# A change to a kernel

A Trainium2 kernel in raw Bass. Each change is traced through the code before it is run; then its result is given, and at the end why.

## The inputs

From the reference program:

~~~python
D_MODEL = 1024
BATCH = 1
SEQ = 512
DEPTH = 2
N_MIXERS = 2
N_SSD_LAYERS = (DEPTH + 1) // 2
N_DSA_LAYERS = DEPTH // 2
EPS = 1e-6
SSD_EXPAND = 2
SSD_D_INNER = SSD_EXPAND * D_MODEL
SSD_HEAD_DIM = 64
SSD_HEADS = SSD_D_INNER // SSD_HEAD_DIM
SSD_GROUPS = 8
SSD_HEADS_PER_GROUP = SSD_HEADS // SSD_GROUPS
SSD_STATE = 128
SSD_CONV = 4
SSD_CHUNK = 128
SSD_GN = SSD_GROUPS * SSD_STATE
SSD_CONV_DIM = SSD_D_INNER + 2 * SSD_GN
SSD_PROJ = SSD_D_INNER + SSD_CONV_DIM + SSD_HEADS
ATT_HEADS = 16
ATT_KV_HEADS = 4
ATT_Q_PER_KV = ATT_HEADS // ATT_KV_HEADS
ATT_HEAD_DIM = 64
IDX_HEADS = 8
IDX_HEAD_DIM = 64
TOPK_MAX = 256
Q_BLOCK = 128
DSA_Q_END = ATT_HEADS * ATT_HEAD_DIM
DSA_K_END = DSA_Q_END + ATT_KV_HEADS * ATT_HEAD_DIM
DSA_V_END = DSA_K_END + ATT_KV_HEADS * ATT_HEAD_DIM
DSA_QI_END = DSA_V_END + IDX_HEADS * IDX_HEAD_DIM
DSA_KI_END = DSA_QI_END + IDX_HEAD_DIM
DSA_PROJ = DSA_KI_END + IDX_HEADS
MOE_GROUPS = 4
MOE_EXPERTS_PER_GROUP = 4
MOE_TOPK = 2
~~~

The reference program's inputs, by name, type and shape:

~~~text
x: float32 [1, 512, 1024]
c: float32 [1, 1024]
ada_w: float32 [2, 1024, 6144]
ada_b: float32 [2, 6144]
norm_mix: float32 [2, 1024]
norm_ffn: float32 [2, 1024]
ssd_w_in: float32 [1, 1024, 6176]
ssd_conv_w: float32 [1, 4, 4096]
ssd_conv_b: float32 [1, 4096]
ssd_dt_bias: float32 [1, 32]
ssd_a_log: float32 [1, 32]
ssd_d: float32 [1, 32]
ssd_norm: float32 [1, 2048]
ssd_w_out: float32 [1, 2048, 1024]
dsa_w_in: float32 [1, 1024, 2120]
dsa_q_norm: float32 [1, 64]
dsa_k_norm: float32 [1, 64]
dsa_w_out: float32 [1, 1024, 1024]
moe_w_group: float32 [2, 1024, 4]
moe_b_group: float32 [2, 4]
moe_w_expert: float32 [2, 1024, 16]
moe_b_expert: float32 [2, 16]
moe_w1: float32 [2, 16, 1024, 256]
moe_w3: float32 [2, 16, 1024, 256]
moe_w2: float32 [2, 16, 256, 1024]
~~~

## The kernel

This version passes the check below. Parts that the changes do not touch are left out, as marked.

~~~python
from contextlib import ExitStack
import numpy as np
import concourse.bass as bass
from concourse import mybir
F32 = mybir.dt.float32
I32 = mybir.dt.int32
ALU = mybir.AluOpType
ACT = mybir.ActivationFunctionType
AX = mybir.AxisListType
P = 128
D = 1024
SEQ = 512
NT = SEQ // P
KD = D // P
# ... lines 15 to 18 left out
G = 8
HEADS = 32
HD = 64
# ... lines 22 to 34 left out
OFF_QI, OFF_KI, OFF_WI = 1536, 2048, 2112
NG, EG = 4, 4
NE = NG * EG
FH = 256
HALF = P // 2
NP = NE // 2
OVER = 2 * SEQ // (HALF + 1)
NB = NP + OVER
OVER_AT = tuple(range(HALF, SEQ, P))
ADA_SLOT = KD * D
EXPERT_SLOT = KD * 2 * FH + 2 * D
PER_USE = {
    "n_sq": NT, "n_rs": 1, "n_xn": NT, "n_col": 1, "n_tr": KD, "n_ev0": KD // 2, "n_ev1": KD // 2,
# ... lines 48 to 58 stand in the diff
def build(nc, t):
    with ExitStack() as ctx:
        def sb(name, shape, dt=F32):
# ... lines 62 to 74 stand in the diff
            return not isinstance(value, int) or value > 0
        def chunks_before(u):
            tt, kv = u // 4, u % 4
            return 4 * (tt * (tt + 1) // 2) + kv * (tt + 1) + u // 2
        def xo_bank(tt, hh):
# ... lines 80 to 91 stand in the diff
        ident = sb("ident", [P, P])
        upto = sb("upto", [P, P])
        after = sb("after", [P, P])
        before = sb("before", [P, P])
# ... lines 96 to 113 left out
        work = sb("work", [P, 18944])
        class Carve:
            def __init__(self):
                self.at = 0
            def __call__(self, *shape, dt=F32):
# ... lines 119 to 125 left out
                    v = v.rearrange("p (a b) -> p a b", b=shape[1])
                if len(shape) == 3:
# ... lines 128 to 134 stand in the diff
        cv = Carve()
        yT = cv(CT, SEQ)
        zs = [cv(NT, GC) for _ in range(2)]
        upad_at = cv.at
# ... lines 139 to 156 left out
        xbcT = [xn_flat[:, i * 2048:(i + 1) * 2048].rearrange("p (a b) -> p a b", b=SEQ) for i in range(2)]
        mv = Carve()
        xg = [mv(D) for _ in range(2)]
        xgT = [mv(KD, P) for _ in range(2)]
# ... lines 161 to 167 stand in the diff
        lg = mv(NT, NG + NE)
        gsh, cand, goh, ein, oh1, oh2, m4 = (mv(NT, 4) for _ in range(7))
        prod = mv(NT, NE)
        picked = [mv(2, NT, NE) for _ in range(3)]
        M = mv(2, NT, NE)
        MM, rank, toff = (mv(NT, NE) for _ in range(3))
        g1, g2, g3, wc1, wc2, mx1, mx2 = (mv(NT) for _ in range(7))
        tot, over, cumi, base2 = (mv(NE) for _ in range(4))
        past = mv(NT, NE)
# ... lines 177 to 188 stand in the diff
        qT = av(8, SEQ)
        kT = av(KVH, SEQ)
        qiT = av(4, SEQ)
        kiT = av(SEQ)
# ... lines 193 to 204 left out
        nmx, rinv = av(4, 4), av(QH)
        rsum = av(2, QH)
# ... lines 207 to 214 stand in the diff
        late_sum = [zs[1].rearrange("p a b -> p (a b)"), work[:, upad_at:upad_at + D]]
        wq = [ada_buf[:, i * 4096:(i + 1) * 4096].rearrange("p (k f) -> p k f", k=KD) for i in range(2)]
        wkv = wts[:, 0:4096].rearrange("p (k f) -> p k f", k=KD)
        wqi = wts[:, 4096:8192].rearrange("p (k f) -> p k f", k=KD)
# ... lines 219 to 221 left out
        dsa_in = t["dsa_w_in"][0].rearrange("(p k) n -> p k n", k=KD)
# ... lines 223 to 228 left out
        def overflow(eng, l):
            eng.wait_ge(sem(f"over_ids.{l}"), count(f"over_ids.{l}", 1))
# ... lines 231 to 241 stand in the diff
            def load_ada(i, buf, s):
                sp.dma_start(buf, ada_d[i // 6, i % 6]).then_inc(s, 16)
            def load_group(g, par):
                s = sem(f"group_w{par}")
                for dst, col, n in ((0, OFF_X, GC), (GC, OFF_B, NS), (GC + NS, OFF_C, NS), (GC + 2 * NS, OFF_Z, GC)):
                    sp.dma_start(gw[par][:, :, dst:dst + n], w_in[:, :, bass.DynSlice(g * n + col, n)]).then_inc(s, 16)
# ... lines 248 to 264 left out
            def load_expert(l, e, s):
                for i, w in enumerate(("moe_w1", "moe_w3")):
                    src = t[w][l].rearrange("e (p k) f -> e p k f", k=KD)[bass.DynSlice(e, 1)].rearrange("o p k f -> (o p) k f")
                    sp.dma_start(w13[s][:, i], src).then_inc(sem(f"exp13_{s}.{l}"), 16)
            def load_w2(l, e, s):
                src = t["moe_w2"][l].rearrange("e (p k) n -> e p k n", k=2)[bass.DynSlice(e, 1)].rearrange("o p k n -> (o p) k n")
                sp.dma_start(w2s[s], src).then_inc(sem(f"exp2_{s}.{l}"), 16)
            for g in range(G):
                if g == G - 1:
                    sp.wait_ge(sem("pe_z"), NT * G)
                    for n in range(2):
                        load_wo(n)
                    for e in range(2):
                        load_expert(0, e, e)
# ... lines 279 to 286 stand in the diff
            sp.wait_ge(sem("d_late"), 1)
            load_ada(11, ada[0], sem("ada_in"))
            for n in range(3, 8):
                sp.wait_ge(sem("pe_wo"), n - 1)
                load_wo(n)
                if n == 5:
                    sp.wait_ge(sem("d_late"), 2)
# ... lines 294 to 326 stand in the diff
                sp.dma_start(qkw[i * HD:(i + 1) * HD, 1:2], t["dsa_k_norm"].rearrange("o (d a) -> d (o a)", a=1)).then_inc(sem("wqi_in"), 16)
            sp.dma_start(wiw, dsa_in[:, :, OFF_WI:OFF_WI + IH]).then_inc(sem("wqi_in"), 16)
            for i in range(2):
                sp.dma_start(wq[i], dsa_in[:, :, OFF_Q + i * 512:OFF_Q + (i + 1) * 512]).then_inc(sem("wq_in"), 16)
            sp.dma_start(wkv, dsa_in[:, :, OFF_K:OFF_K + 512]).then_inc(sem("wkv_in"), 16)
# ... lines 332 to 344 left out
            for i in range(NT):
                sp.wait_ge(sem("x_up.4"), count("x_up.4", i + 1))
# ... lines 347 to 349 left out
        def _(pool):
# ... lines 351 to 394 left out
            def step(g, j, par, last):
# ... lines 396 to 401 left out
                if j < NT - 1:
                    pool.wait_ge(sem("d_xdt"), m + 1)
                    if due(g * (NT - 1) + j):
                        pool.wait_ge(sem("pe_st"), count("pe_st", g * (NT - 1) + j))
                    pool.tensor_tensor(xd.rearrange("p (h d) -> p h d", d=HD), xdt.rearrange("p (h d) -> p h d", d=HD),
                                       bc(dte[:, j, bass.DynSlice(g * JH, JH)], HD), ALU.mult).then_inc(sem("p_xd"), 1)
                pool.wait_ge(sem("d_y"), count("d_y", m + 1))
                pool.wait_ge(sem("d_zs"), m + 1)
# ... lines 410 to 430 left out
            def moe(l):
                norm(1 + 2 * l)
                pool.wait_ge(sem(f"xn_stored.{l}"), count(f"xn_stored.{l}", 16))
                pool.wait_ge(sem(f"d_idx.{l}"), count(f"d_idx.{l}", 1))
                filling = overflow(pool, l)
                def gather(b):
                    if due(2 * (b - 1)):
                        pool.wait_ge(sem(f"pe_t.{l}"), count(f"pe_t.{l}", 2 * (b - 1)))
                    pool.indirect_dma_start(xg[b % 2], None, xn_dram[l],
# ... lines 440 to 453 stand in the diff
                                                bass.IndirectOffsetOnAxis(ap=sloti[:, c, tt:tt + 1], axis=0)
                                                ).then_inc(sem(f"yg_{tt}.{l}"), 16)
                return filling
            moe(0)
# ... lines 458 to 465 left out
        def _(pe):
            credit(pe, [n for n in CREDIT if n[:2] == "pe"])
            def mm(out, lhsT, rhs, k, n):
                return pe.matmul(out, lhsT, rhs, start=(k == 0), stop=(k == n - 1))
# ... lines 470 to 473 left out
            def norm(i):
                pe.wait_ge(sem(f"n_xn.{i}"), count(f"n_xn.{i}", NT))
                for k in range(KD):
# ... lines 477 to 480 left out
                    last.then_inc(sem(f"n_tr.{i}"), 1)
# ... lines 482 to 484 left out
            def gate(i, banks):
                for k in range(KD):
                    last = pe.matmul(bank[banks[k // 4]][:, (k % 4) * P:(k % 4 + 1) * P],
                                     modcol[:, 3 * i + 2, k:k + 1].broadcast_to([P, P]), ident[:], start=True, stop=True)
                    if k % 4 == 3:
                        last.then_inc(sem(f"pe_gate.{i}"), 1)
            pe.wait_ge(sem("consts"), 1)
            pe.wait_ge(sem("par_in"), 160)
# ... lines 493 to 506 left out
            def project_x(gn, par, j):
                n = gn * NT + j
                if due(n - 1):
                    pe.wait_ge(sem("a_xe"), n - 1)
                for k in range(KD):
                    last = mm(bank[j % 2][:], gw[par][:, k, j * P:(j + 1) * P], hT[:, k, :], k, KD)
                last.then_inc(sem("pe_x"), 1)
            def project_z(gn, par, j):
                n = gn * NT + j
                if due(n):
                    pe.wait_ge(sem("d_zs"), n)
# ... lines 518 to 534 left out
                last.then_inc(sem("pe_xt"), 1)
# ... lines 536 to 538 left out
                          ).then_inc(sem("pe_cb"), 1)
# ... lines 540 to 559 left out
                last.then_inc(sem("pe_y"), 1)
# ... lines 561 to 573 left out
            pe.wait_ge(sem("group_w0"), 64)
# ... lines 575 to 610 left out
            pe.wait_ge(sem("a_ye"), count("a_ye", G * NT))
            pe.wait_ge(sem("d_ad"), count("d_ad", G))
# ... lines 613 to 630 left out
            def moe(l):
# ... lines 632 to 642 left out
                pe.matmul(bank[5][:, 0:NT * NE], before[:], m2, start=True, stop=True)
                pe.matmul(bank[5][:, NT * NE:2 * NT * NE], ones[:], m2, start=True, stop=True).then_inc(sem(f"pe_rank.{l}"), 1)
                pe.wait_ge(sem(f"d_r.{l}"), count(f"d_r.{l}", 1))
# ... lines 646 to 653 stand in the diff
                        for k in range(4):
                            kk_ = hh * 4 + k
                            last = pe.transpose(bank[hh][:, k * P:(k + 1) * P], xg[par][:, kk_:D:KD], ident[:])
                        last.then_inc(sem(f"pe_t.{l}"), 1)
                def rows_ready(b):
                    pe.wait_ge(sem(f"t_ev0.{l}"), count(f"t_ev0.{l}", b + 1))
# ... lines 660 to 681 stand in the diff
                    for k in range(2):
                        last = pe.transpose(bank[4][:, k * P:(k + 1) * P], hid[:, k:FH:2], ident[:])
                    last.then_inc(sem(f"pe_ht.{l}"), 1)
                def hidden_ready(b):
# ... lines 686 to 757 stand in the diff
            for j in range(5):
# ... lines 759 to 769 left out
            def index(tt):
# ... lines 771 to 773 left out
                for h in range(IH):
# ... lines 775 to 777 left out
                    rows = slice((h % 2) * HD, (h % 2 + 1) * HD)
# ... lines 779 to 813 left out
            def scores(u):
                tt, kv = u // 4, u % 4
                w = (tt + 1) * P
                for i in range(4):
                    h = 4 * kv + i
                    rows = slice((h % 2) * HD, (h % 2 + 1) * HD)
# ... lines 820 to 823 left out
            def turn_weights(u):
                tt = u // 4
                base = chunks_before(u)
# ... lines 827 to 856 left out
            def project_out(tt, q):
                hh = q // 2
# ... lines 859 to 884 left out
        def _(act):
# ... lines 886 to 891 left out
                        act.wait_ge(sem("x_up"), (i - 1) * NT + tt + 1)
# ... lines 893 to 900 left out
            s = sem("par_in")
# ... lines 902 to 911 left out
            act.wait_ge(sem("c_in"), 16)
# ... lines 913 to 919 left out
            def conv_in(gn, par, j):
# ... lines 921 to 923 left out
                act.wait_ge(sem("pe_x"), n + 1)
# ... lines 925 to 927 left out
                act.activation(cacc[j % 2], bank[j % 2][:], ACT.Identity, bias=gp[par][:, j, 4:5],
                               scale=gp[par][:, j, 3:4]).then_inc(sem("a_xe"), 1)
            def conv_tanh(gn, j):
                n = gn * NT + j
                act.wait_ge(sem("d_cv"), n + 1)
                act.activation(th[j % 2], cacc[j % 2], ACT.Tanh).then_inc(sem("a_th"), 1)
            def z_tanh(gn, j):
                n = gn * NT + j
                act.wait_ge(sem("pe_z"), n + 1)
                if due(n):
                    act.wait_ge(sem("d_zs"), n)
                act.activation(zt, bank[2][:, 0:GC], ACT.Tanh, scale=0.5).then_inc(sem("a_zt"), 1)
# ... lines 940 to 986 left out
            def moe(l):
                i = 1 + 2 * l
                squares(i)
                act.wait_ge(sem(f"x_up.{i}"), count(f"x_up.{i}", NT))
                s = sem(f"rt_in.{l}")
                act.dma_start(rtw[:, :, 0:NG], t["moe_w_group"][l].rearrange("(p k) n -> p k n", k=KD)).then_inc(s, 16)
# ... lines 993 to 999 stand in the diff
                act.wait_ge(sem(f"d_g.{l}"), count(f"d_g.{l}", 1))
# ... lines 1001 to 1007 stand in the diff
                    for k in range(4):
# ... lines 1009 to 1015 stand in the diff
                    act.activation(mth, bank[2 + par][:, 0:FH], ACT.Tanh, scale=0.5).then_inc(sem(f"a_mt.{l}"), 1)
                def hidden_turned(b):
                    act.wait_ge(sem(f"pe_ht.{l}"), count(f"pe_ht.{l}", b + 1))
# ... lines 1019 to 1071 stand in the diff
                copy(qiT[:, j, :] if j < 4 else kiT, bank[j % 2][:]).then_inc(sem("a_qi"), 1)
            def rectify(tt):
# ... lines 1074 to 1112 left out
            def turned_weights(u):
                base = chunks_before(u)
                if due(u // 2):
                    act.wait_ge(sem("pe_pv"), u // 2)
                for c in range(u // 4 + 1):
                    act.wait_ge(sem("pe_pt"), base + c + 1)
                    copy(PT[u % 2][:, c, :], bank[4 + (base + c) % 2][:]).then_inc(sem("a_pt"), 1)
# ... lines 1120 to 1135 left out
        def _(dve):
# ... lines 1137 to 1176 left out
            def gate(i, banks, dst):
                for hh in range(2):
                    dve.wait_ge(sem(f"pe_gate.{i}"), count(f"pe_gate.{i}", hh + 1))
                    dve.tensor_copy(dst.rearrange("p (q k) -> p k q", k=KD)[:, 4 * hh:4 * hh + 4, :],
                                    bank[banks[hh]][:].rearrange("p (k q) -> p k q", k=4)).then_inc(sem(f"d_gate.{i}"), 1)
# ... lines 1182 to 1187 left out
                dve.wait_ge(sem("par_in"), 160)
# ... lines 1189 to 1231 left out
                dve.wait_ge(sem("a_xe"), n + 1)
# ... lines 1233 to 1236 left out
                ins.then_inc(sem("d_cv"), 1)
            def conv_silu(gn, par, j):
                n = gn * NT + j
                dve.wait_ge(sem("a_th"), n + 1)
# ... lines 1241 to 1243 left out
                dve.wait_ge(sem("a_zt"), n + 1)
                stt(zs[par][:, j], zt, 1.0, bank[2][:, 0:GC], ALU.add, ALU.mult).then_inc(sem("d_zs"), 1)
# ... lines 1246 to 1255 left out
                    dve.wait_ge(sem("pe_xt"), m + 1)
                    dve.tensor_tensor(heads(xdt), heads(bank[3][:, 0:GC]), bc(dt[:, j, hs], HD), ALU.mult).then_inc(sem("d_xdt"), 1)
# ... lines 1258 to 1264 left out
                    dve.wait_ge(sem("pe_cb"), m + 1)
# ... lines 1266 to 1269 left out
                    dve.wait_ge(sem("pe_y"), m + 1)
# ... lines 1271 to 1311 left out
            for tt in range(NT):
                dve.wait_ge(sem("pe_wo"), CT // 2 - 2 + tt + 1)
                for hh in range(2):
                    half = slice(hh * 512, (hh + 1) * 512)
# ... lines 1316 to 1324 left out
            def moe(l):
# ... lines 1326 to 1392 left out
                dve.tensor_copy(idx, bank[6][:, 0:NB]).then_inc(sem(f"d_idx.{l}"), 1)
# ... lines 1394 to 1403 left out
                dve.reciprocal(g1, g1)
# ... lines 1405 to 1411 stand in the diff
                    for k in range(4):
# ... lines 1413 to 1477 stand in the diff
            dve.drain()
# ... lines 1479 to 1541 left out
            def output(tt, hh):
                half = slice(hh * 512, (hh + 1) * 512)
                dve.wait_ge(sem("pe_xo"), 2 * tt + hh + 1)
                dve.tensor_tensor(xo[hh], xo_bank(tt, hh)[:], gatebc1[:, half], ALU.mult).then_inc(sem("d_xo"), 1)
                dve.drain()
                ins = dve.tensor_tensor(x[:, tt, half], x[:, tt, half], xo[hh], ALU.add)
                if hh == 1:
                    ins.then_inc(sem("x_up.3"), 1)
# ... lines 1550 to 1567 left out
def kernel(**inputs):
# ... lines 1569 to 1578 left out
    result = run_bass_kernel_spmd(nc, [arrays], core_ids=[0])
    return result.results[0]["out"]
~~~

## The check

Each version is built for the chip and then run in the instruction-level simulator with its race detector on. The run must end, and the outputs must be finite and agree with the reference within bounds. A version can fail by a data race, a semaphore race, a deadlock, NaN or inf, wrong values, a read of memory that it has not written, or a refusal by the build. The simulator fills memory that was never written with NaN and refuses most reads of bytes that still belong to an earlier tile.

## Change 1, to the kernel above

~~~diff
--- before.py
+++ after.py
@@ -48,11 +48,17 @@
     "pe_gate": 2, "d_gate": 2, "x_up": NT,
     "xn_stored": 16, "rt_in": 64, "pe_rt": 1, "d_g": 1, "d_e": 1, "a_r": 2, "d_m": 1, "pe_rank": 1, "d_r": 1,
     "pe_idx": 1, "d_idx": 1, "over_ids": 1,
-    **{f"exp13_{s}": 32 * (NP // 2 + (OVER + 3 - s) // 4) for s in range(4)},
-    **{f"exp2_{s}": 16 * (NP // 2 + (OVER + 3 - s) // 4) for s in range(4)},
-    "y_stored_0": 16 * ((NB + 1) // 2), "y_stored_1": 16 * (NB // 2),
-    "pe_t": 2 * NB, "t_ev0": NB, "t_ev1": NB, "pe_h": NB, "a_mt": NB, "d_hid": NB, "pe_ht": NB, "a_ht": NB, "pe_o": NB,
-    "d_yo": NB, "yg_0": 32, "yg_1": 32, "yg_2": 32, "yg_3": 32,
+    "yg_0": 32, "yg_1": 32, "yg_2": 32, "yg_3": 32,
+}
+BY_LAYER = ("pe_t", "t_ev0", "t_ev1", "pe_h", "a_mt", "d_hid", "pe_ht", "a_ht", "pe_o", "d_yo",
+            *(f"y_stored_{i}" for i in range(2)), *(f"exp13_{s}" for s in range(6)), *(f"exp2_{s}" for s in range(6)))
+SECOND_LIFE = {
+    **{f"exp13_{s}.1": (f"ada_first0{s}", 16) for s in range(4)}, "exp13_4.1": ("ada_first10", 16), "exp13_5.1": ("ada_first11", 16),
+    "exp2_0.1": ("group_w0", 16 * G * 2), "exp2_1.1": ("group_w1", 16 * G * 2), "exp2_2.1": ("wo_in0", 64), "exp2_3.1": ("wo_in1", 64),
+    "exp2_4.1": ("ada_first12", 16), "exp2_5.1": ("ada_first13", 16), "y_stored_0.1": ("c_in", 16), "y_stored_1.1": ("par_in", 160),
+    "pe_t.1": ("pe_x", G * NT), "t_ev0.1": ("d_cv", G * NT), "t_ev1.1": ("a_xe", G * NT), "pe_h.1": ("pe_y", G * NT),
+    "a_mt.1": ("a_th", G * NT), "d_hid.1": ("d_zs", G * NT), "pe_ht.1": ("pe_xt", G * NT), "a_ht.1": ("a_zt", G * NT),
+    "pe_o.1": ("pe_cb", G * NT), "d_yo.1": ("d_xdt", G * NT),
 }
 CREDIT = ("pe_df", "pe_st", "pe_yt", "d_bt", "a_ex", "a_yn", "a_ye", "d_skip", "d_cb", "d_w", "d_y", "d_st", "d_mu",
           "d_ad", "p_y")
@@ -62,13 +68,17 @@
             return ctx.enter_context(nc.sbuf_tensor(name, shape, dt))
         sems = {}
         def sem(name):
-            name = name.split(".")[0]
+            if name.split(".")[0] not in BY_LAYER:
+                name = name.split(".")[0]
+            name = SECOND_LIFE.get(name, (name, 0))[0]
             if name not in sems:
-                sems[name] = ctx.enter_context(nc.semaphore(name))
+                sems[name] = ctx.enter_context(nc.semaphore(name.replace(".", "_l")))
             return sems[name]
         def count(name, value):
             base, _, use = name.partition(".")
-            if use:
+            if use and base in BY_LAYER:
+                value = value + SECOND_LIFE.get(name, (name, 0))[1]
+            elif use:
                 value = value + (int(use) - (base == "x_up")) * PER_USE[base]
             return value + (base in CREDIT)
         def due(value):
@@ -80,12 +90,19 @@
             return bank[6] if tt == NT - 1 and hh == 1 else bank[7]
         def xo_freed(tt, hh):
             return 2 * tt if tt == NT - 1 else 2 * tt + hh
+        def over_slot(ob):
+            return (2 * (NP % 3) + ob) % 6
+        def over_freed(ob):
+            return NP - 3 + ob // 2 + 1 if ob < 6 else NP + ob - 6 + 1
+        def over_use(ob):
+            s = over_slot(ob)
+            return sum(1 for p in range(NP) if p % 3 == s // 2) + sum(1 for o in range(ob) if over_slot(o) == s)
         def credit(eng, names):
             for name in names:
                 eng.sem_inc(sem(name), 1)
         bank = [ctx.enter_context(nc.psum_tensor(f"bank{i}", [P, 512], F32)) for i in range(8)]
         xn_dram = [nc.dram_tensor(f"xn_rows{l}", (SEQ, D), F32, kind="Internal").ap() for l in range(2)]
-        y_dram = nc.dram_tensor("slot_rows", ((NB + 1) * P, D), F32, kind="Internal").ap()
+        y_dram = nc.dram_tensor("slot_rows", (NB * P, D), F32, kind="Internal").ap()
         x = sb("x_res", [P, NT, D])
         xn = sb("xn", [P, NT, D])
         wts = sb("wts", [P, 4 * EXPERT_SLOT])
@@ -128,7 +145,7 @@
                     v = v.rearrange("p (a b c) -> p a b c", b=shape[1], c=shape[2])
                 return v
         xn_flat = xn[:].rearrange("p t d -> p (t d)")
-        slot = [wts[:, i * EXPERT_SLOT:(i + 1) * EXPERT_SLOT] for i in range(4)]
+        slot = [wts[:, i * EXPERT_SLOT:(i + 1) * EXPERT_SLOT] for i in range(4)] + [work[:, 18944 - EXPERT_SLOT:]]
         ada_buf = wts[:, 2 * EXPERT_SLOT:2 * EXPERT_SLOT + ADA_SLOT]
         hT_flat = wts[:, 2 * EXPERT_SLOT + ADA_SLOT:]
         hT = hT_flat.rearrange("p (k t) -> p k t", k=KD)
@@ -161,7 +178,8 @@
         mth, mh1, hid = mv(FH), mv(FH), mv(FH)
         hidT = mv(2, P)
         yo = [mv(D) for _ in range(2)]
-        yg = [[mv(D) for _ in range(2)] for _ in range(2)] + [xg, [v.rearrange("p k t -> p (k t)") for v in xgT]]
+        yg = [[slot[4][:, (2 * i + c) * D:(2 * i + c + 1) * D] for c in range(2)] for i in range(2)] + [
+            xg, [v.rearrange("p k t -> p (k t)") for v in xgT]]
         gatebc = mv(D)
         rtw = mv(KD, NG + NE)
         rtb = mv(NG + NE)
@@ -177,12 +195,14 @@
         first, slf, rowf, blk = (mv(2, NT) for _ in range(4))
         sloti = mv(2, NT, dt=I32)
         rowi = mv(2, NT, dt=I32)
-        R = mv(8, P)
+        R = xg[0].rearrange("p (n r) -> p n r", n=8)
         Bm = mv(8, NB)
         idx = mv(NB, dt=I32)
         ovt = mv(OVER, NE)
         ovf = mv(OVER)
         ovi = mv(OVER + 1, dt=I32)
+        low_w2 = work[:, 18944 - EXPERT_SLOT - 2 * D:18944 - EXPERT_SLOT]
+        assert mv.at <= 18944 - EXPERT_SLOT - 2 * D, mv.at
         av = Carve()
         qkn = av(QH * HD + 2 * KVH * HD)
         V = av(NT, KVH * HD)
@@ -207,8 +227,12 @@
         gatebc1 = av(D)
         Sm = [xn_flat[:, i * 2048:(i + 1) * 2048].rearrange("p (a b) -> p a b", b=SEQ) for i in range(2)]
         sqs = xn_flat[:, 0:QK_HEADS * HD]
-        w13 = [s[:, 0:KD * 2 * FH].rearrange("p (w k f) -> p w k f", w=2, k=KD) for s in slot]
-        w2s = [s[:, KD * 2 * FH:].rearrange("p (k n) -> p k n", k=2) for s in slot]
+        up_parts = [s[:, 0:KD * 2 * FH] for s in slot]
+        down_parts = [s[:, KD * 2 * FH:] for s in slot]
+        up_parts.insert(4, xn_flat)
+        down_parts.insert(4, low_w2)
+        w13 = [s.rearrange("p (w k f) -> p w k f", w=2, k=KD) for s in up_parts]
+        w2s = [s.rearrange("p (k n) -> p k n", k=2) for s in down_parts]
         gw = [s.rearrange("p (k f) -> p k f", k=KD) for s in slot[0:2]]
         wo_ssd = [hT_flat[:, i * 2048:(i + 1) * 2048].rearrange("p (c n) -> p c n", c=2) for i in range(2)]
         ada = [ada_buf.rearrange("p (k n) -> p k n", k=KD), yT.rearrange("p c t -> p (c t)").rearrange("p (k n) -> p k n", k=KD)]
@@ -231,11 +255,6 @@
             return eng.value_load(ovi[0:1, OVER:OVER + 1], min_val=0, max_val=OVER)
         def filled(eng, filling, ob):
             return eng.If(ob < filling)
-        def top_up(eng, filling, per_block):
-            for ob in range(OVER):
-                with eng.If(filling < ob + 1):
-                    for name, n in per_block:
-                        eng.sem_inc(sem(name.format(par=ob % 2, slot=ob % 4)), n)
         block = ctx.enter_context(nc.Block())
         @block.sync
         def _(sp):
@@ -279,8 +298,8 @@
                         load_w2(0, e, e)
                 ssd_loads(g, g % 2, g >= G - 2)
                 if g == 0:
-                    for n in range(0, (OVER + 1) * P, SEQ):
-                        rows = min(SEQ, (OVER + 1) * P - n)
+                    for n in range(0, OVER * P, SEQ):
+                        rows = min(SEQ, OVER * P - n)
                         sp.dma_start(y_dram[NP * P + n:NP * P + n + rows, :], t["x"][0, 0:rows, :]).then_inc(sem("rows_set"), 16)
             sp.wait_ge(sem("pe_wo"), 1)
             load_wo(2)
@@ -294,33 +313,34 @@
                     load_expert(0, 2, 2)
                     load_w2(0, 2, 2)
             def moe_loads(l):
+                sp.wait_ge(sem(f"x_up.{1 + 2 * l}"), count(f"x_up.{1 + 2 * l}", NT))
+                load_expert(l, 5, 5)
+                load_w2(l, 5, 5)
+                sp.wait_ge(sem(f"xn_stored.{l}"), count(f"xn_stored.{l}", 16))
+                load_expert(l, 4, 4)
+                load_w2(l, 4, 4)
                 sp.wait_ge(sem(f"pe_rt.{l}"), count(f"pe_rt.{l}", 1))
                 load_expert(l, 3, 3)
                 load_w2(l, 3, 3)
-                with sp.Fori(0, NP // 2 - 1) as i:
-                    for par in range(2):
-                        sp.wait_ge(sem(f"pe_h.{l}"), count(f"pe_h.{l}", i * 2 + par + 1))
-                        for side in range(2):
-                            load_expert(l, i * 4 + 2 * par + side + 4, 2 * par + side)
-                        sp.wait_ge(sem(f"pe_o.{l}"), count(f"pe_o.{l}", i * 2 + par + 1))
-                        for side in range(2):
-                            load_w2(l, i * 4 + 2 * par + side + 4, 2 * par + side)
+                for p in range(3, NP):
+                    sp.wait_ge(sem(f"pe_h.{l}"), count(f"pe_h.{l}", p - 2))
+                    for side in range(2):
+                        load_expert(l, 2 * p + side, 2 * (p % 3) + side)
+                    sp.wait_ge(sem(f"pe_o.{l}"), count(f"pe_o.{l}", p - 2))
+                    for side in range(2):
+                        load_w2(l, 2 * p + side, 2 * (p % 3) + side)
                 filling = overflow(sp, l)
-                with sp.Fori(0, (OVER + 3) // 4) as i:
-                    for q in range(4):
-                        ob = i * 4 + q
-                        with filled(sp, filling, ob):
-                            e = sp.value_load(ovi[0:1, bass.DynSlice(ob, 1)], min_val=0, max_val=NE - 1)
-                            freed = ob + NP - (1, 2, 2, 3)[q]
-                            sp.wait_ge(sem(f"pe_h.{l}"), count(f"pe_h.{l}", freed))
-                            load_expert(l, e, q)
-                            sp.wait_ge(sem(f"pe_o.{l}"), count(f"pe_o.{l}", freed))
-                            load_w2(l, e, q)
-                return filling
-            filling = moe_loads(0)
+                for ob in range(OVER):
+                    with filled(sp, filling, ob):
+                        e = sp.value_load(ovi[0:1, ob:ob + 1], min_val=0, max_val=NE - 1)
+                        sp.wait_ge(sem(f"pe_h.{l}"), count(f"pe_h.{l}", over_freed(ob)))
+                        load_expert(l, e, over_slot(ob))
+                        sp.wait_ge(sem(f"pe_o.{l}"), count(f"pe_o.{l}", over_freed(ob)))
+                        load_w2(l, e, over_slot(ob))
+            moe_loads(0)
+            sp.wait_ge(sem("d_fin"), 1)
+            sp.dma_start(wqi, dsa_in[:, :, OFF_QI:OFF_QI + 512]).then_inc(sem("wqi_in"), 16)
             sp.wait_ge(sem("x_up.2"), count("x_up.2", NT))
-            top_up(sp, filling, (("exp13_{slot}", 32), ("exp2_{slot}", 16)))
-            sp.dma_start(wqi, dsa_in[:, :, OFF_QI:OFF_QI + 512]).then_inc(sem("wqi_in"), 16)
             for i in range(2):
                 sp.dma_start(kiw[:, :, i * HD:(i + 1) * HD], dsa_in[:, :, OFF_KI:OFF_KI + HD]).then_inc(sem("wqi_in"), 16)
                 sp.dma_start(qkw[i * HD:(i + 1) * HD, 0:1], t["dsa_q_norm"].rearrange("o (d a) -> d (o a)", a=1)).then_inc(sem("wqi_in"), 16)
@@ -440,14 +460,18 @@
                                             bass.IndirectOffsetOnAxis(ap=idx[:, b:b + 1], axis=0)).then_inc(sem(f"gath{l}_{b % 2}"), 16)
                 for b in range(NP):
                     gather(b)
-                for b in range(NP, NB):
-                    with pool.If(filling > b - NP):
-                        gather(b)
+                for first_ob in range(0, OVER, 5):
+                    with pool.If(filling > first_ob):
+                        for b in range(NP + first_ob, NP + first_ob + 5):
+                            with pool.If(filling > b - NP):
+                                gather(b)
                 for i in range(2):
                     pool.wait_ge(sem(f"y_stored_{i}.{l}"), count(f"y_stored_{i}.{l}", 16 * (NP // 2)))
-                for b in range(NP, NB):
-                    with pool.If(filling > b - NP):
-                        pool.wait_ge(sem(f"y_stored_{b % 2}.{l}"), count(f"y_stored_{b % 2}.{l}", 16 * (b // 2 + 1)))
+                for first_ob in range(0, OVER, 5):
+                    with pool.If(filling > first_ob):
+                        for b in range(NP + first_ob, NP + first_ob + 5):
+                            with pool.If(filling > b - NP):
+                                pool.wait_ge(sem(f"y_stored_{b % 2}.{l}"), count(f"y_stored_{b % 2}.{l}", 16 * (b // 2 + 1)))
                 for tt in range(NT):
                     for c in range(2):
                         pool.indirect_dma_start(yg[tt][c], None, y_dram,
@@ -646,8 +670,9 @@
                 for n in range(8):
                     last = mm(bank[6][:, 0:NB], R[:, n, :], Bm[:, n, :], n, 8)
                 last.then_inc(sem(f"pe_idx.{l}"), 1)
-                def turn_rows(b, par, n):
-                    pe.wait_ge(sem(f"gath{l}_{par}"), count(f"gath{l}_{par}", n * 16 + 16))
+                def turn_rows(b):
+                    par = b % 2
+                    pe.wait_ge(sem(f"gath{l}_{par}"), 16 * (b // 2) + 16)
                     for hh in range(2):
                         if due(b):
                             pe.wait_ge(sem(f"t_ev{hh}.{l}"), count(f"t_ev{hh}.{l}", b))
@@ -660,22 +685,25 @@
                     pe.wait_ge(sem(f"t_ev1.{l}"), count(f"t_ev1.{l}", b + 1))
                     if due(b - 1):
                         pe.wait_ge(sem(f"d_hid.{l}"), count(f"d_hid.{l}", b - 1))
-                def up_pair(b, par, n):
+                def up_pair(b):
+                    par, s = b % 2, 2 * (b % 3)
                     rows_ready(b)
                     for side in range(2):
-                        pe.wait_ge(sem(f"exp13_{2 * par + side}.{l}"), count(f"exp13_{2 * par + side}.{l}", n * 32 + 32))
+                        pe.wait_ge(sem(f"exp13_{s + side}.{l}"), count(f"exp13_{s + side}.{l}", 32 * (b // 3) + 32))
                     for k in range(KD):
                         for side in range(2):
                             half = slice(side * HALF, (side + 1) * HALF)
-                            last = mm(bank[2 + par][half, :], xgT[par][:, k, half], w13[2 * par + side][:, :, k, :], k, KD)
+                            last = mm(bank[2 + par][half, :], xgT[par][:, k, half], w13[s + side][:, :, k, :], k, KD)
                     last.then_inc(sem(f"pe_h.{l}"), 1)
-                def up_over(b, par, s, n):
+                def up_over(ob):
+                    b, s = NP + ob, over_slot(ob)
+                    par = b % 2
                     rows_ready(b)
-                    pe.wait_ge(sem(f"exp13_{s}.{l}"), count(f"exp13_{s}.{l}", n * 32 + 32))
+                    pe.wait_ge(sem(f"exp13_{s}.{l}"), count(f"exp13_{s}.{l}", 32 * over_use(ob) + 32))
                     for k in range(KD):
                         last = mm(bank[2 + par][:], xgT[par][:, k, :], w13[s][:, :, k, :], k, KD)
                     last.then_inc(sem(f"pe_h.{l}"), 1)
-                def turn_hidden(b, par):
+                def turn_hidden(b):
                     pe.wait_ge(sem(f"d_hid.{l}"), count(f"d_hid.{l}", b + 1))
                     if due(b):
                         pe.wait_ge(sem(f"a_ht.{l}"), count(f"a_ht.{l}", b))
@@ -686,72 +714,63 @@
                     pe.wait_ge(sem(f"a_ht.{l}"), count(f"a_ht.{l}", b + 1))
                     if due(b):
                         pe.wait_ge(sem(f"d_yo.{l}"), count(f"d_yo.{l}", b))
-                def down_pair(b, par, n):
+                def down_pair(b):
+                    s = 2 * (b % 3)
                     hidden_ready(b)
                     for side in range(2):
-                        pe.wait_ge(sem(f"exp2_{2 * par + side}.{l}"), count(f"exp2_{2 * par + side}.{l}", n * 16 + 16))
+                        pe.wait_ge(sem(f"exp2_{s + side}.{l}"), count(f"exp2_{s + side}.{l}", 16 * (b // 3) + 16))
                     for hh in range(2):
                         for k in range(2):
                             for side in range(2):
                                 half = slice(side * HALF, (side + 1) * HALF)
                                 last = mm(bank[6 + hh][half, :], hidT[:, k, half],
-                                          w2s[2 * par + side][:, k, hh * 512:(hh + 1) * 512], k, 2)
+                                          w2s[s + side][:, k, hh * 512:(hh + 1) * 512], k, 2)
                     last.then_inc(sem(f"pe_o.{l}"), 1)
-                def down_over(b, s, n):
+                def down_over(ob):
+                    b, s = NP + ob, over_slot(ob)
                     hidden_ready(b)
-                    pe.wait_ge(sem(f"exp2_{s}.{l}"), count(f"exp2_{s}.{l}", n * 16 + 16))
+                    pe.wait_ge(sem(f"exp2_{s}.{l}"), count(f"exp2_{s}.{l}", 16 * over_use(ob) + 16))
                     for hh in range(2):
                         for k in range(2):
                             last = mm(bank[6 + hh][:], hidT[:, k, :], w2s[s][:, k, hh * 512:(hh + 1) * 512], k, 2)
                     last.then_inc(sem(f"pe_o.{l}"), 1)
                 pe.wait_ge(sem(f"d_idx.{l}"), count(f"d_idx.{l}", 1))
-                turn_rows(0, 0, 0)
-                up_pair(0, 0, 0)
-                turn_rows(1, 1, 0)
-                up_pair(1, 1, 0)
-                turn_hidden(0, 0)
-                turn_rows(2, 0, 1)
-                down_pair(0, 0, 0)
-                def pair(i, turn_last):
-                    for par in range(2):
-                        b, n = i * 2 + par, i + par
-                        up_pair(b, par, i)
-                        turn_hidden(b - 1, 1 - par)
-                        if par == 0 or turn_last:
-                            turn_rows(b + 1, 1 - par, n)
-                        down_pair(b - 1, 1 - par, n - 1)
-                with pe.Fori(1, NP // 2 - 1) as i:
-                    pair(i, True)
-                pair(NP // 2 - 1, False)
+                turn_rows(0)
+                up_pair(0)
+                turn_rows(1)
+                for b in range(1, NP):
+                    up_pair(b)
+                    turn_hidden(b - 1)
+                    if b < NP - 1:
+                        turn_rows(b + 1)
+                    down_pair(b - 1)
                 filling = overflow(pe, l)
                 with filled(pe, filling, 0):
-                    turn_rows(NP, 0, NP // 2)
-                    up_over(NP, 0, 0, NP // 2)
-                turn_hidden(NP - 1, 1)
+                    turn_rows(NP)
+                    up_over(0)
+                turn_hidden(NP - 1)
                 with filled(pe, filling, 1):
-                    turn_rows(NP + 1, 1, NP // 2)
-                down_pair(NP - 1, 1, NP // 2 - 1)
-                with pe.Fori(0, (OVER + 3) // 4) as i:
-                    for q in range(4):
-                        ob = i * 4 + q
-                        b, par, ahead = ob + NP, q % 2, (q + 1) // 4
-                        with filled(pe, filling, ob + 1):
-                            up_over(b + 1, 1 - par, (q + 1) % 4, i + NP // 2 + ahead)
-                        with filled(pe, filling, ob):
-                            turn_hidden(b, par)
-                        with filled(pe, filling, ob + 2):
-                            turn_rows(b + 2, par, i * 2 + (q + 2) // 2 + NP // 2)
-                        with filled(pe, filling, ob):
-                            down_over(b, q, i + NP // 2)
-                return filling
+                    turn_rows(NP + 1)
+                down_pair(NP - 1)
+                for first_ob in range(0, OVER, 5):
+                    with filled(pe, filling, first_ob):
+                        for ob in range(first_ob, first_ob + 5):
+                            with filled(pe, filling, ob):
+                                if ob < OVER - 1:
+                                    with filled(pe, filling, ob + 1):
+                                        up_over(ob + 1)
+                                turn_hidden(NP + ob)
+                                if ob < OVER - 2:
+                                    with filled(pe, filling, ob + 2):
+                                        turn_rows(NP + ob + 2)
+                                down_over(ob)
             pe.wait_ge(sem("x_up.1"), count("x_up.1", NT))
             pe.wait_ge(sem("d_late"), 2)
             ada_columns(late_sum[0])
             ada_columns(late_sum[1], KD).then_inc(sem("pe_ada"), 1)
-            filling = moe(0)
+            moe(0)
             gate(2, (2, 3))
             norm(2)
-            top_up(pe, filling, (("pe_t", 2), ("pe_h", 1), ("pe_ht", 1), ("pe_o", 1)))
             hT_ready(2)
             pe.wait_ge(sem("wqi_in"), 16 * 8)
             pe.wait_ge(sem("d_gate.2"), count("d_gate.2", 2))
@@ -993,7 +1012,7 @@
                 act.dma_start(rtw[:, :, NG:], t["moe_w_expert"][l].rearrange("(p k) n -> p k n", k=KD)).then_inc(s, 16)
                 act.dma_start(rtb[:, 0:NG], row_bc(t["moe_b_group"][l], NG)).then_inc(s, 16)
                 act.dma_start(rtb[:, NG:], row_bc(t["moe_b_expert"][l], NE)).then_inc(s, 16)
-                act.wait_ge(sem("rows_set"), 16 * (-(-(OVER + 1) * P // SEQ)))
+                act.wait_ge(sem("rows_set"), 16 * (-(-OVER * P // SEQ)))
                 act.wait_ge(sem(f"n_xn.{i}"), count(f"n_xn.{i}", NT))
                 act.dma_start(xn_dram[l].rearrange("(t p) d -> p t d", p=P), xn[:]).then_inc(sem(f"xn_stored.{l}"), 16)
                 norm(i)
@@ -1001,7 +1020,8 @@
                 act.activation(gsh, gsh, ACT.Exp).then_inc(sem(f"a_r.{l}"), 1)
                 act.wait_ge(sem(f"d_e.{l}"), count(f"d_e.{l}", 1))
                 act.activation(g2, g2, ACT.Exp).then_inc(sem(f"a_r.{l}"), 1)
-                def turned(b, par):
+                def turned(b):
+                    par = b % 2
                     act.wait_ge(sem(f"pe_t.{l}"), count(f"pe_t.{l}", b * 2 + 2))
                     if due(b - 1):
                         act.wait_ge(sem(f"pe_h.{l}"), count(f"pe_h.{l}", b - 1))
@@ -1009,7 +1029,8 @@
                         act.activation(xgT[par][:, 4 + k, :], bank[1][:, k * P:(k + 1) * P], ACT.Identity,
                                        bias=modcol[:, 3 * i, 4 + k:5 + k], scale=acol[:, i, 4 + k:5 + k])
                     act.drain().then_inc(sem(f"t_ev1.{l}"), 1)
-                def gate_tanh(b, par):
+                def gate_tanh(b):
+                    par = b % 2
                     act.wait_ge(sem(f"pe_h.{l}"), count(f"pe_h.{l}", b + 1))
                     if due(b):
                         act.wait_ge(sem(f"d_hid.{l}"), count(f"d_hid.{l}", b))
@@ -1019,53 +1040,41 @@
                     if due(b):
                         act.wait_ge(sem(f"pe_o.{l}"), count(f"pe_o.{l}", b))
                     copy(hidT.rearrange("p a b -> p (a b)"), bank[4][:, 0:2 * P]).then_inc(sem(f"a_ht.{l}"), 1)
-                def result(b, par):
+                def result(b):
                     act.wait_ge(sem(f"d_yo.{l}"), count(f"d_yo.{l}", b + 1))
-                    act.dma_start(y_dram.rearrange("(b p) d -> b p d", p=P)[bass.DynSlice(b, 1)].rearrange("o p d -> (o p) d"),
-                                  yo[par]).then_inc(sem(f"y_stored_{par}.{l}"), 16)
+                    act.dma_start(y_dram[b * P:(b + 1) * P, :], yo[b % 2]).then_inc(sem(f"y_stored_{b % 2}.{l}"), 16)
                 act.wait_ge(sem(f"d_idx.{l}"), count(f"d_idx.{l}", 1))
-                turned(0, 0)
-                gate_tanh(0, 0)
-                turned(1, 1)
-                gate_tanh(1, 1)
-                hidden_turned(0)
-                turned(2, 0)
-                result(0, 0)
-                def pair(i, turn_last):
-                    for par in range(2):
-                        b = i * 2 + par
-                        gate_tanh(b, par)
-                        hidden_turned(b - 1)
-                        if par == 0 or turn_last:
-                            turned(b + 1, 1 - par)
-                        result(b - 1, 1 - par)
-                with act.Fori(1, NP // 2 - 1) as ii:
-                    pair(ii, True)
-                pair(NP // 2 - 1, False)
+                turned(0)
+                gate_tanh(0)
+                turned(1)
+                for b in range(1, NP):
+                    gate_tanh(b)
+                    hidden_turned(b - 1)
+                    if b < NP - 1:
+                        turned(b + 1)
+                    result(b - 1)
                 filling = overflow(act, l)
                 with filled(act, filling, 0):
-                    turned(NP, 0)
-                    gate_tanh(NP, 0)
+                    turned(NP)
+                    gate_tanh(NP)
                 hidden_turned(NP - 1)
                 with filled(act, filling, 1):
-                    turned(NP + 1, 1)
-                result(NP - 1, 1)
-                with act.Fori(0, (OVER + 1) // 2) as ii:
-                    for par in range(2):
-                        ob = ii * 2 + par
-                        b = ob + NP
-                        with filled(act, filling, ob + 1):
-                            gate_tanh(b + 1, 1 - par)
-                        with filled(act, filling, ob):
-                            hidden_turned(b)
-                        with filled(act, filling, ob + 2):
-                            turned(b + 2, par)
-                        with filled(act, filling, ob):
-                            result(b, par)
-                return filling
-            filling = moe(0)
+                    turned(NP + 1)
+                result(NP - 1)
+                for first_ob in range(0, OVER, 5):
+                    with filled(act, filling, first_ob):
+                        for ob in range(first_ob, first_ob + 5):
+                            with filled(act, filling, ob):
+                                if ob < OVER - 1:
+                                    with filled(act, filling, ob + 1):
+                                        gate_tanh(NP + ob + 1)
+                                hidden_turned(NP + ob)
+                                if ob < OVER - 2:
+                                    with filled(act, filling, ob + 2):
+                                        turned(NP + ob + 2)
+                                result(NP + ob)
+            moe(0)
             squares(2)
-            top_up(act, filling, (("t_ev1", 1), ("a_mt", 1), ("a_ht", 1), ("y_stored_{par}", 16)))
             norm(2)
             for j in range(5):
                 act.wait_ge(sem("pe_qi"), j + 1)
@@ -1405,7 +1414,8 @@
                 dve.drain()
                 ts_(wc1, g1, 0.5, None, ALU.mult)
                 tt_(wc2, wc1, g2, ALU.mult)
-                def turned(b, par):
+                def turned(b):
+                    par = b % 2
                     dve.wait_ge(sem(f"pe_t.{l}"), count(f"pe_t.{l}", b * 2 + 1))
                     if due(b - 1):
                         dve.wait_ge(sem(f"pe_h.{l}"), count(f"pe_h.{l}", b - 1))
@@ -1413,65 +1423,60 @@
                         dve.tensor_scalar(xgT[par][:, k, :], bank[0][:, k * P:(k + 1) * P], acol[:, i, k:k + 1],
                                           modcol[:, 3 * i, k:k + 1], ALU.mult, ALU.add)
                     dve.drain().then_inc(sem(f"t_ev0.{l}"), 1)
-                def hidden(b, par):
+                def hidden(b):
+                    par = b % 2
                     dve.wait_ge(sem(f"a_mt.{l}"), count(f"a_mt.{l}", b + 1))
                     stt(mh1, mth, 1.0, bank[2 + par][:, 0:FH], ALU.add, ALU.mult)
                     dve.drain()
                     if due(b):
                         dve.wait_ge(sem(f"pe_ht.{l}"), count(f"pe_ht.{l}", b))
                     dve.tensor_tensor(hid, mh1, bank[2 + par][:, FH:2 * FH], ALU.mult).then_inc(sem(f"d_hid.{l}"), 1)
-                def result(b, par, n):
+                def result(b):
+                    par = b % 2
                     dve.wait_ge(sem(f"pe_o.{l}"), count(f"pe_o.{l}", b + 1))
-                    if due(n * 16):
-                        dve.wait_ge(sem(f"y_stored_{par}.{l}"), count(f"y_stored_{par}.{l}", n * 16))
+                    if due(b // 2):
+                        dve.wait_ge(sem(f"y_stored_{par}.{l}"), count(f"y_stored_{par}.{l}", 16 * (b // 2)))
                     dve.tensor_tensor(yo[par][:, 0:512], bank[6][:], gatebc[:, 0:512], ALU.mult)
                     dve.tensor_tensor(yo[par][:, 512:], bank[7][:], gatebc[:, 512:], ALU.mult)
                     dve.drain().then_inc(sem(f"d_yo.{l}"), 1)
-                turned(0, 0)
-                hidden(0, 0)
-                turned(1, 1)
-                hidden(1, 1)
-                turned(2, 0)
-                result(0, 0, 0)
-                def pair(i, turn_last):
-                    for par in range(2):
-                        b, n = i * 2 + par, i + par
-                        hidden(b, par)
-                        if par == 0 or turn_last:
-                            turned(b + 1, 1 - par)
-                        result(b - 1, 1 - par, n - 1)
-                with dve.Fori(1, NP // 2 - 1) as ii:
-                    pair(ii, True)
-                pair(NP // 2 - 1, False)
+                turned(0)
+                hidden(0)
+                turned(1)
+                for b in range(1, NP):
+                    hidden(b)
+                    if b < NP - 1:
+                        turned(b + 1)
+                    result(b - 1)
                 filling = overflow(dve, l)
                 with filled(dve, filling, 0):
-                    turned(NP, 0)
-                    hidden(NP, 0)
+                    turned(NP)
+                    hidden(NP)
                 with filled(dve, filling, 1):
-                    turned(NP + 1, 1)
-                result(NP - 1, 1, NP // 2 - 1)
-                with dve.Fori(0, (OVER + 1) // 2) as ii:
-                    for par in range(2):
-                        ob = ii * 2 + par
-                        b, n = ob + NP, ii + NP // 2
-                        with filled(dve, filling, ob + 1):
-                            hidden(b + 1, 1 - par)
-                        with filled(dve, filling, ob + 2):
-                            turned(b + 2, par)
-                        with filled(dve, filling, ob):
-                            result(b, par, n)
+                    turned(NP + 1)
+                result(NP - 1)
+                for first_ob in range(0, OVER, 5):
+                    with filled(dve, filling, first_ob):
+                        for ob in range(first_ob, first_ob + 5):
+                            with filled(dve, filling, ob):
+                                if ob < OVER - 1:
+                                    with filled(dve, filling, ob + 1):
+                                        hidden(NP + ob + 1)
+                                if ob < OVER - 2:
+                                    with filled(dve, filling, ob + 2):
+                                        turned(NP + ob + 2)
+                                result(NP + ob)
                 if l == 0:
-                    gate(2, (2, 3), gatebc1)
+                    dve.drain().then_inc(sem("d_fin"), 1)
                 for tt in range(NT):
                     dve.wait_ge(sem(f"yg_{tt}.{l}"), count(f"yg_{tt}.{l}", 32))
                     stt(x[:, tt], yg[tt][0], wc1[:, tt:tt + 1], x[:, tt], ALU.mult, ALU.add)
                     dve.drain()
                     stt(x[:, tt], yg[tt][1], wc2[:, tt:tt + 1], x[:, tt], ALU.mult, ALU.add
                         ).then_inc(sem(f"x_up.{2 + 2 * l}"), 1)
-                return filling
-            filling = moe(0)
+                if l == 0:
+                    gate(2, (2, 3), gatebc1)
+            moe(0)
             norm(2)
-            top_up(dve, filling, (("t_ev0", 1), ("d_hid", 1), ("d_yo", 1)))
             dve.wait_ge(sem("pe_wi"), 1)
             dve.tensor_scalar(wi.rearrange("p t h -> p (t h)"), bank[2][:, 0:NT * IH], IH ** -0.5, None, ALU.mult).then_inc(sem("d_wi"), 1)
             dve.tensor_copy(sel[:, 0, 0:P], causal[:])
~~~

### Trace

1. Hunks in order.
- Per-use counts: exp, y_stored and block semaphores become per layer; SECOND_LIFE maps layer 1 onto SSD semaphores.
- `sem`/`count` follow this.
- `over_slot`, `over_freed` and `over_use` are added, and `y_dram` loses one block.
- A fifth slot lies at `work[:, 12800:18944]`.
- `yg[0..1]` move into that slot, `R` moves onto `xg[0]`, and `low_w2` is `work[:, 10752:12800]`.
- Six expert slots: index 4 is `xn_flat` plus `low_w2`, index 5 is the work tail.
- `top_up` is removed.
- SP: early loads of experts 5 and 4, then unrolled loads; `wqi` waits for `d_fin`.
- Pool, PE, ACT and DVE: overflow guarded in groups of 5, and on PE, ACT and DVE loops unrolled; the DVE `gate(2)` moves after the x updates.

2. Constants. NP = 8, OVER = 1024 // 65 = 15, NB = 23, EXPERT_SLOT = 4096 + 2048 = 6144. Groups at 0, 5 and 10 cover 0..14 exactly, so `range(first_ob, first_ob + 5)` never passes 14. `over_slot`: (4 + ob) % 6, giving ob 0 → 4, 1 → 5, 2 → 0, 4 → 2, 6 → 4.

3. Are overflow slots free when reloaded? ob 0: slot 4, pairs 2 and 5, last block 5, so 6 completions; `NP - 3 + ob // 2 + 1` = 6. ob 2: pair 6, 7 needed, 7 given. ob 5: slot 3, pair 7, 8 given. ob 6: slot 4 after block NP+0, 9 given. ob 14: slot 0 after ob 8, block 16, 17 given. `over_use(0)` counts p = 2 and 5, so the wait is 32*2+32 = 96, the third load. `over_use(14)` for slot 0: p = 0, 3, 6 plus ob 2 and 8, fifth index, wait 192. These agree.

4. Do the pair loads agree? For p = 3 SP waits `pe_h` ≥ 1 and loads experts 6, 7 into slots 0, 1; p = 7 waits for 5 and refills slots 2, 3, last read by block 4. `up_pair(7)` waits 32*(7//3)+32 = 96, the third fill. Initial fills: experts 0, 1, 2 printed before, then 5, 4, 3. All six are covered for layer 0.

5. Space of the carve. xg, xgT 4096; mth, mh1, hid 768; hidT 256; yo 2048; gatebc 1024: 8192. rtw and rtb 180, lg 80, seven small 112, prod 64, picked 384, M 128, three 192, g group 28, tot group 64, past 64, first group 32, two integer tiles 16, Bm 184, idx 23, ovt 240, ovf 15, ovi 16: 10014. The assert allows 10752, so it holds.

6. `R` on `xg[0]`: the matmul `mm(bank[6][:, 0:NB], R[:, n, :], ...)` ends with `pe_idx`, DVE copies `idx` afterwards with `d_idx`, and the Pool waits for `d_idx` before its first gather. The overwrite of `R` is ordered.

7. `yg[0]` on the w13 part of slot 5: the Pool gathers it after `y_stored` for every filled block, which follows `d_yo`, thus `pe_o` and `pe_h`. Every expert load has by then been consumed. Closed.

8. Semaphores. With no `top_up`, a layer 0 shortfall stays in layer 0's names; layer 1 starts at a mapped offset such as `pe_h.1` → (`pe_y`, 32). `pe_x` and the like rise once per (g, j), 32 in all, so bases match where the increments are printed. `group_w0` at 16*G*2 = 256: four loads of 16 over four groups per parity, 256. `gath` waits are now 16*(b//2)+16 per parity: block 7 waits 64, four gathers. Consistent.

9. Now expert 4. SP does
`sp.wait_ge(sem(f"xn_stored.{l}"), ...)`, then `load_expert(l, 4, 4)`, whose destination `w13[4]` is `xn_flat`, all 4096 columns of `xn`. Who still reads `xn`? One reader is the ACT-issued store `act.dma_start(xn_dram[l]..., xn[:])`; its completion is what `xn_stored` counts, so that reader closes. The other is PE: its `norm(i)` starts with `pe.wait_ge(sem(f"n_xn.{i}"), count(f"n_xn.{i}", NT))` and runs KD rounds, each ending `last.then_inc(sem(f"n_tr.{i}"), 1)`. The operand lines are left out, but the wait on the finished `xn` leaves `xn` as the source of those transposes into the router's columns, and ACT runs its matching `norm(i)`.

10. Does anything place these PE reads before the store completes? ACT issues the store after `n_xn.{i}` and only afterwards calls `norm(i)`, which evacuates the turned tiles. The store therefore depends on the same event that frees PE to begin, not on PE finishing. SP waits on `x_up.1` and `xn_stored.0`; the `pe_rt` wait, which would imply finished transposes, comes after expert 4's loads and guards only expert 3. PE also has `ada_columns(late_sum[0])` and `ada_columns(late_sum[1], KD)` ahead of `moe(0)`, which pushes its reads later. SP's DMA write and PE's reads of `xn` thus have no order between them. The Trainium skill's architecture page states that engines run in parallel and meet only through semaphores. The same holds in layer 1.

11. `low_w2` beside the late reads: `yT` takes CT*SEQ = 8192 (it is viewed as KD × D), `zs` 2048, so `upad_at` = 10240 and `late_sum[1]` is work columns 10240..11263. `load_w2(0, 4, 4)` writes 10752..12799, overlapping 512 columns. PE reads `late_sum[1]` after `x_up.1` and `d_late`; no printed wait in `moe_loads` refers to `pe_ada`. Left-out lines might make `n_xn` follow `pe_ada`, so this is a second, less certain race.

12. Remaining places. `wqi` occupies wts 4096..8191 (slots 0 and 1) and waits for `d_fin`, raised after the last result, so every matmul has ended. `gate(2)` on DVE moved after the reads of `yg`; PE still waits for `d_gate.2` before proceeding, and PE's own gate needs no DVE step of that stage. `rows_set`: 1920 rows in four DMAs, 64 expected. No deadlock is seen.

13. Weighing. The overwrite of `xn` by expert 4 while PE may still transpose it is unordered in both layers and comes first among the faults; the `late_sum[1]` overlap is adjacent. Wrong router scores could follow, but the race detector would meet the unordered accesses first. Forecast: a data race on `xn`, with the hidden transpose operands the main doubt.

Verdict before the run: it fails with a data race (chance of passing: 10 in 100).

### Result

The version failed with a data race.

~~~text
RaceCondition: Single-core race (core 0)
WRITE(xn) without proper synchronization with prior op READ(xn) which is PE instruction #1213, but this WRITE is only synchronized with PE instructions through #1212. The current op is SDMA packets on HWDGE queue of SP (qSPDynamicHW) engines 0,1,2,3,4,5,6,7,8,9,10,11,12,13,14,15 (#75 on engine 0).
Prior Instruction I-3162 :  PE Matmult wait:S[n_xn]>=8 out=[dt.float32@bank0_set:[[512, 128], [1, 128]]] in=[dt.float32@ident_set:[[128, 128], [1, 128]], dt.float32@xn_set:[[4096, 128], [8, 128]]] start_tensor_calc=True stop_tensor_calc=True is_transpose=True tile_size=(128, 128) tile_position=(0, 0) 
Current Instruction I-153 :  SP DMACopy wait:S[xn_stored]>=16 out=[dt.float32@xn_set:[[4096, 128], [1, 2048]]] in=[dt.float32@in_moe_w1_set+1048576:[[2048, 128], [1, 2048]]] queue=qSPDynamicHW mode=Copy oob_is_err=True cce_op=AluOpType.bypass single_packet=False ant_dge_precooked=True  update:S[exp13_4_l0]+=16
~~~

## Trying a fix

Steps 9 and 10 found this. Prior PE #1213 transposes `xn` behind `n_xn` >= 8, norm(1)'s count. The current SP copy into `w13[4]` has `exp13_4_l0` and `xn_stored` >= 16, which reaches PE only through #1212. SP must also await `n_tr`, which closes step 11's `late_sum[1]` overlap too.

~~~diff
--- before.py
+++ after.py
@@ -318,4 +318,5 @@
                 load_w2(l, 5, 5)
                 sp.wait_ge(sem(f"xn_stored.{l}"), count(f"xn_stored.{l}", 16))
+                sp.wait_ge(sem(f"n_tr.{1 + 2 * l}"), count(f"n_tr.{1 + 2 * l}", KD))
                 load_expert(l, 4, 4)
                 load_w2(l, 4, 4)
~~~

`n_tr.1` gives 8 + 8 = 16 and `n_tr.3` gives 32, so all transposes of the norm precede expert 4. In layer 0 `ada_columns(late_sum[1], KD)` also precedes them on PE. PE's transposes need no expert 4, so no wait cycle appears. Expert 3 keeps `pe_rt`. The doubts are hidden readers of the work tail under expert 5's early load, especially in layer 1, and the reused semaphores, which this run never reached. Chance of passing: 77 in 100.

The patched version passed the check.

The pass, not repeated on a chip, bears out the cure: `n_tr` adds the missing order and gives up only the overlap of expert 4's loads with the transposes. "closes step 11's `late_sum[1]` overlap too" is likely false: the message's order through #1212 likely covers both `ada_columns` calls already. That PE's `norm` follows them inside `moe(0)` rests on left-out lines. No run tested layer 1's wait alone.

## Why change 1 failed

A completion count orders a writer behind the access that it counts, and behind whatever that access had waited for; another reader released by the same event, on another engine than the writer's, needs an order of its own before the write, by a wait on it or on something that its last read must precede. The rule comes from the Trainium skill's architecture page: engines meet only through semaphores, and unsynced access to one memory is a real hazard.

Before the change, the printed expert destinations all lay in `wts` slots, so no expert load overwrote `xn`. A chip could take weights as router input.

The trace in hindsight. The first forecast was right: steps 9 and 10 decided it, and the message confirms the transpose operand that step 9 inferred from left-out lines.

Step 10, "guards only expert 3", is false: SP runs in order, so the `for p in range(3, NP)` and overflow loads also stand behind `pe_rt`.

Step 11's "second, less certain race" is likely false. Both `ada_columns` calls precede `moe(0)`, where `norm(1)` likely stands, and the first expert 4 copy is already ordered behind PE's instructions before that norm's transposes. `load_w2(0, 4, 4)` follows that copy on SP.

The failing run stopped in layer 0, so step 10's claim for layer 1 was not shown by it. The patched version passed with the wait in both layers.

To carry over. When a buffer is reused as a DMA destination, list every engine that reads its old contents and find, for each, a wait that its last read must precede; the completion of one reader's store does not cover another engine released by the same semaphore.
